# A change to a kernel

A Trainium2 kernel in Tile for eight cores. Each change is traced through the code before it is run; then its result is given, and at the end why.

## The inputs

From the reference program:

~~~python
D_MODEL = 1024
BATCH = 1
SEQ = 2048
DEPTH = 1
N_META = 16
D_MIX = D_MODEL
D_CONV = D_MIX // 2
CONV_HEADS = 8
CONV_WIDTH = 3
D_RET = D_MIX - D_CONV
RET_HEADS = 4
RET_HEAD_DIM = D_RET // RET_HEADS
CHUNK = 128
ROPE_BASE = 10000.0
EPS = 1e-6
N_PROJ = 8
kernel_name = "hymba_conv_retention_hybrid"
_drawn_inputs = setup_float32
def setup_float32(seed: int = 0) -> dict:
    key = jax.random.key(0)
    ks = jax.random.split(key, 8)
    x = jax.random.normal(ks[0], (BATCH, SEQ, D_MODEL), jnp.float32)
    meta = jax.random.normal(ks[1], (N_META, D_MODEL), jnp.float32)
    norm1_g = 1.0 + 0.02 * jax.random.normal(ks[2], (D_MODEL,), jnp.float32)
    w_in = jax.random.normal(ks[3], (D_MODEL, N_PROJ * D_CONV), jnp.float32) * D_MODEL ** -0.5
    conv_w = jax.random.normal(ks[4], (CONV_WIDTH, D_CONV), jnp.float32) * CONV_WIDTH ** -0.5
    ret_norm_g = 1.0 + 0.02 * jax.random.normal(ks[5], (D_RET,), jnp.float32)
    w_out = jax.random.normal(ks[6], (D_MIX, D_MODEL), jnp.float32) * D_MIX ** -0.5
    final_g = 1.0 + 0.02 * jax.random.normal(ks[7], (D_MODEL,), jnp.float32)
    return {"x": x, "meta": meta, "norm1_g": norm1_g, "w_in": w_in, "conv_w": conv_w,
            "ret_norm_g": ret_norm_g, "w_out": w_out, "final_g": final_g}
def setup_float32(seed=0):
    import zlib
    import numpy as np
    out = dict(_drawn_inputs(seed))
    spreads = {}
    factors = {'norm1_g': 2.678, 'ret_norm_g': 7.685, 'final_g': 2.863}
    for name, (base, spread) in spreads.items():
        noise = np.random.default_rng([zlib.crc32(name.encode()), seed]).standard_normal(out[name].shape)
        drawn = base * np.exp(spread * noise) if base else spread * noise
        out[name] = __import__('jax').numpy.asarray(drawn.astype(out[name].dtype))
    for name, factor in factors.items():
        out[name] = (out[name] * factor).astype(out[name].dtype)
    return out
def setup_inputs():
    return {k: jnp.asarray(v).astype(jnp.bfloat16) for k, v in setup_float32(0).items()}
~~~

## The kernel

This version passes the check below.

~~~python
from contextlib import ExitStack
import numpy as np
import concourse.bass as bass
import concourse.tile as tile
from concourse import mybir
from concourse.libnrt import (
    PhysicalAddress,
    get_dma_mask_from_physical,
    logical_to_physical_core_id,
)
BF = mybir.dt.bfloat16
F32 = mybir.dt.float32
ALU = mybir.AluOpType
ACT = mybir.ActivationFunctionType
ENG = mybir.EngineType
GROUPS = [list(range(8))]
NH, HD = 4, 128
NM = 16
EPS = 1e-6
T_K, T_Q, T_M, T_VA, T_VB, T_SA, T_SB, T_MASK, T_NB, T_0, T_N = 0, 4, 8, 9, 13, 17, 21, 25, 33, 41, 42
def input_shard_spec():
    return {"x": (None, ("core_a", "core_b", "hbm"), None)}
def _bf16(a):
    return np.asarray(a, dtype=np.float32).astype(mybir.dt.np(BF))
def _tables():
    lg = np.log(1.0 - 2.0 ** (-5.0 - np.arange(NH, dtype=np.float64)))
    half = HD // 2
    freqs = 1.0 / (10000.0 ** (np.arange(half, dtype=np.float64) / half))
    ang = np.arange(NM + 2048, dtype=np.float64)[:, None] * freqs[None, :]
    c, s = np.cos(ang), np.sin(ang)
    rot = np.concatenate([c, c, -s, s], axis=1)
    cT, sT = ([t[NM:].T.reshape(half, 8, 256).transpose(1, 0, 2) for t in (c, s)])
    rotT = np.concatenate([np.concatenate([cT, cT], axis=1), np.concatenate([-sT, sT], axis=1)], axis=2)
    i = np.arange(128, dtype=np.float64)[:, None]
    eye = np.eye(128)
    mask = (np.arange(128)[None, :] >= np.arange(128)[:, None]).astype(np.float64)
    quad = np.tile(np.eye(32), (4, 4))
    cst = np.concatenate([eye, mask, quad], axis=1)
    lG = 128 * lg
    t = np.zeros((8, 128, T_N))
    for r in range(8):
        t[r, :, T_K:T_K + 4] = np.exp((127 - i) * lg)
        t[r, :, T_Q:T_Q + 4] = np.exp((i - 127) * lg) * HD ** -0.5
        t[r, :16, T_M] = np.exp((15 - i[:16, 0]) * lg[r // 2] + 9 * lG[r // 2])
        t[r, :, T_VA:T_VA + 4] = np.exp((8 - 2 * r) * lG)
        t[r, :, T_VB:T_VB + 4] = np.exp((7 - 2 * r) * lG)
        t[r, :, T_SA:T_SA + 4] = np.exp((2 * r - 8) * lG)
        t[r, :, T_SB:T_SB + 4] = np.exp((2 * r - 7) * lG)
        t[r, :, T_MASK:T_MASK + 8] = (np.arange(8) < r)[None, :]
        if r:
            t[r, :, T_NB + r - 1] = 1.0
    t[0, :, T_0] = 1.0
    return _bf16(rot), _bf16(rotT), _bf16(cst), t.astype(np.float32)
def _to_rank0(arm):
    base = arm.logical - arm.logical % 8
    phys0 = logical_to_physical_core_id(base, arm.node_id_4, trn_type="TRN2")
    pa0 = PhysicalAddress.from_phys(phys0, node_id=arm.node_id_4)
    out = {}
    for r in range(1, 8):
        ph = logical_to_physical_core_id(base + r, arm.node_id_4, trn_type="TRN2")
        out[r] = get_dma_mask_from_physical(ph, phys0)
    return pa0, out
def kernel(tc, ins, outs):
    nc = tc.nc
    x, meta, w_in, conv_w = ins["x"], ins["meta"], ins["w_in"], ins["conv_w"]
    w_out, out = ins["w_out"], outs[0]
    rot_np, rotT_np, cst_np, tab_np = _tables()
    rot_d = nc.inline_tensor(rot_np, name="rot_table")
    rotT_d = nc.inline_tensor(rotT_np, name="rotT_table")
    cst_d = nc.inline_tensor(cst_np, name="cst_table")
    tab_d = nc.inline_tensor(tab_np, name="core_table")
    with (
        tc.sbuf_pool(name="sb", bufs=1) as sb,
        tc.sbuf_pool(name="wk", bufs=2) as wk,
        tc.psum_pool(name="ps", bufs=8) as ps,
        tc.manual_schedule(engines={ENG.PE, ENG.DVE, ENG.Activation, ENG.Pool, ENG.SP}),
    ):
        def psum(shape, dt, name):
            return ps.tile(shape, dt, name=name, tag="a")
        zero = sb.tile([128, 512], BF, name="zero")
        nc.vector.memset(zero[:], 0.0)
        mhalf = sb.tile([128, 8], F32, name="mhalf")
        nc.vector.memset(mhalf[:], -0.5)
        eps = sb.tile([128, 1], F32, name="eps")
        nc.vector.memset(eps[:], EPS)
        xmT = sb.tile([128, 8, 32], BF, name="xmT")
        nc.gpsimd.memset(xmT[:], 0.0)
        ones = sb.tile([128, 128], BF, name="ones")
        nc.vector.memset(ones[:], 1.0)
        xt = [sb.tile([128, 1024], BF, name=f"xt{c}") for c in range(2)]
        for c in range(2):
            nc.sync.dma_start(out=xt[c][:], in_=x[0, c * 128:(c + 1) * 128, :])
        cst = sb.tile([128, 384], BF, name="cst")
        ident, mask = cst[:, 0:128], cst[:, 128:256]
        fold = sb.tile([128, 128], F32, name="fold")
        vec = sb.tile([24, 128], BF, name="vec")
        nc.scalar.dma_start(out=vec[0:8, :], in_=ins["norm1_g"].rearrange("(a b) -> a b", b=128))
        nc.scalar.dma_start(out=cst[:, 0:128], in_=cst_d[:, 0:128])
        nc.scalar.preload_act_table(ACT.Silu)
        pid = nc.scalar.partition_id()
        tab = sb.tile([128, T_N], F32, name="tab")
        nc.scalar.dma_start(out=tab[:], in_=tab_d[bass.ds(pid, 1), :, :].rearrange("a p f -> p (a f)"))
        rot = sb.tile([128, 2, 256], BF, name="rot")
        mt = sb.tile([NM, 1024], BF, name="mt")
        nc.gpsimd.dma_start(out=mt[:], in_=meta[:, :])
        rotm = sb.tile([NM, 256], BF, name="rotm")
        nc.gpsimd.dma_start(out=rotm[:], in_=rot_d[0:NM, :])
        vec2 = sb.tile([16, 128], BF, name="vec2")
        nc.gpsimd.dma_start(out=vec2[0:4, :], in_=ins["ret_norm_g"].rearrange("(a b) -> a b", b=128))
        nc.gpsimd.dma_start(out=vec2[4:16, :], in_=conv_w.rearrange("k (a b) -> (k a) b", b=128))
        SL = {n: i for i, n in enumerate(["cx", "cb", "cc", "cg", "q", "k", "v", "rg"])}
        w = {}
        wd = []
        def wload(dst, src, back):
            d = nc.sync.dma_start(out=dst, in_=src)
            if len(wd) >= back:
                tc.add_manual_dep(
                    d.ins, wd[-back].ins.name,
                    mybir.DependencyInfo(mybir.DependencyClass.Sync, mybir.DependencyReason.DATA),
                    reason="few weight loads in flight")
            wd.append(d)
        wev = [sb.tile([128, 16, 512], BF, name=f"wev{i}") for i in range(2)]
        fg = sb.tile([128, 1024], BF, name="fg")
        wo = sb.tile([128, 8, 1024], BF, name="wo")
        for n in ["k", "v", "q", "cx", "cc", "cg", "cb", "rg"]:
            i = ["k", "v", "q", "cx"].index(n) if n in ("k", "v", "q", "cx") else None
            t = sb.tile([128, 8, 512], BF, name=f"w_{n}") if i is None else wev[i // 2][:, i % 2 * 8:i % 2 * 8 + 8, :]
            src = w_in[:, SL[n] * 512:SL[n] * 512 + 512].rearrange("(kt p) c -> p kt c", p=128)
            cuts = {"k": (0, 1, 2, 4, 6, 8), "v": (0, 2, 4, 8)}.get(n, (0, 4, 8))
            for lo, hi in zip(cuts, cuts[1:]):
                wload(t[:, lo:hi, :], src[:, lo:hi, :],
                      {"k": 5, "v": 4, "q": 3, "cx": 3, "cb": 3, "rg": 3}.get(n, 2))
            w[n] = t
        wo_src = w_out.rearrange("(kt p) c -> p kt c", p=128)
        for h in range(4):
            wload(wo[:, 2 * h:2 * h + 2, :], wo_src[:, 2 * h:2 * h + 2, :], 3)
        wload(fg[:], ins["final_g"].rearrange("(a b) -> a b", a=1).broadcast_to([128, 1024]), 3)
        fgq = sb.tile([128, 256], BF, name="fgq")
        for h in range(4):
            nc.sync.dma_start(
                out=fgq[h * 32:h * 32 + 32, :],
                in_=ins["final_g"][h * 256:h * 256 + 256].rearrange("(a b) -> a b", a=1).broadcast_to([32, 256]))
        xr = [sb.tile([128, 256], BF, name=f"xr{q}") for q in range(2)]
        for q in range(2):
            for h in range(4):
                nc.sync.dma_start(out=xr[q][h * 32:h * 32 + 32, :],
                                  in_=x[0, 128 + q * 32:160 + q * 32, h * 256:h * 256 + 256])
        pw = psum([128, 512], F32, "pw")
        for _ in range(7):
            nc.tensor.matmul(pw[:], zero[:, 0:128], zero[:], start=True, stop=True)
        def invrms(ms, rows, name):
            r = sb.tile([128, 1], F32, name=name)
            nc.vector.tensor_scalar(ms[:rows], ms[:rows], EPS, None, ALU.add)
            nc.gpsimd.tensor_tensor(r[:rows], ms[:rows], mhalf[:rows, 0:1], ALU.pow)
            return r
        g1 = sb.tile([128, 8], F32, name="g1")
        xRa = [sb.tile([128, 3, 128], BF, name=f"xRa{c}") for c in range(2)]
        xRb = [sb.tile([128, 5, 128], BF, name=f"xRb{c}") for c in range(2)]
        xT = sb.tile([128, 8, 260], BF, name="xT")
        rs = [None, None]
        ms = [wk.tile([128, 1], F32, name=f"ms{c}") for c in range(2)]
        def square(c):
            junk = wk.tile([128, 1024], BF, name="junk", tag="junk")
            nc.scalar.activation(junk[:], xt[c][:], ACT.Square, scale=1.0 / 32, accum_out=ms[c][:])
            rs[c] = invrms(ms[c], 128, f"rx{c}")
        def tposed(c):
            if c == 0:
                pv = psum([128, 8], BF, "pv")
                nc.tensor.transpose(pv[:], vec[0:8, :], ident[0:8, 0:8])
                nc.vector.tensor_copy(g1[:], pv[:])
            pa = psum([128, 3, 128], BF, "pta")
            pb_ = psum([128, 5, 128], BF, "ptb")
            for k in range(8):
                nc.tensor.transpose(pa[:, k, :] if k < 3 else pb_[:, k - 3, :],
                                    xt[c][:, k * 128:(k + 1) * 128], ident)
            for k in range(3):
                nc.scalar.activation(xRa[c][:, k, :], pa[:, k, :], ACT.Copy, scale=g1[:, k:k + 1])
            nc.vector.tensor_tensor(xRb[c][:], pb_[:], g1[:, 3:8].unsqueeze(2).broadcast_to([128, 5, 128]), ALU.mult)
        tposed(0)
        tposed(1)
        nc.scalar.dma_start(out=rot[:], in_=rot_d[bass.ds(pid * 256 + NM, 256), :].rearrange("(c p) f -> p c f", c=2))
        square(0)
        junk = wk.tile([128, 1024], BF, name="junk", tag="junk")
        mm = wk.tile([128, 1], F32, name="mm")
        nc.vector.scalar_tensor_tensor(junk[:NM], mt[:], 1.0 / 1024, mt[:], ALU.mult, ALU.mult, accum_out=mm[:NM])
        rm = invrms(mm, NM, "rm")
        square(1)
        nc.scalar.dma_start(out=cst[:, 128:384], in_=cst_d[:, 128:384])
        rotT = sb.tile([128, 2, 256], BF, name="rotT")
        nc.scalar.dma_start(out=rotT[:].rearrange("p a b -> p (a b)"),
                            in_=rotT_d[bass.ds(pid, 1), :, :].rearrange("a p f -> p (a f)"))
        tkq = []
        for c in range(2):
            t = sb.tile([128, 8], F32, name=f"tkq{c}")
            nc.vector.tensor_scalar(t[:], tab[:, T_K:T_K + 8], rs[c][:], None, ALU.mult)
            tkq.append(t)
        epsq = []
        for c in range(2):
            e = sb.tile([128, 4], F32, name=f"epsq{c}")
            nc.vector.tensor_tensor(e[:], tkq[c][:, 4:8], tkq[c][:, 4:8], ALU.mult)
            nc.vector.reciprocal(e[:], e[:])
            nc.vector.tensor_scalar(e[:], e[:], EPS, None, ALU.mult)
            epsq.append(e)
        def proj_tok(c, n, p=None, ks=range(8)):
            if p is None:
                p = psum([128, 512], F32, f"pj_{n}")
            for k in ks:
                nc.tensor.matmul(p[:], xRa[c][:, k, :] if k < 3 else xRb[c][:, k - 3, :], w[n][:, k, :],
                                 start=(k == 0), stop=(k == 7))
            return p
        def rotary(raw, rows, nh, tb, dst):
            t2 = wk.tile([128, 4, 128], BF, name="t2")
            cb = tb[:rows, 0:128].unsqueeze(1).broadcast_to([rows, nh, 128])
            nc.vector.tensor_tensor(dst[:rows, 0:nh], raw[:rows, 0:nh], cb, ALU.mult)
            for a, b in ((0, 64), (64, 0)):
                sbt = tb[:rows, 128 + a:192 + a].unsqueeze(1).broadcast_to([rows, nh, 64])
                nc.vector.tensor_tensor(t2[:rows, 0:nh, a:a + 64], raw[:rows, 0:nh, b:b + 64], sbt, ALU.mult)
            nc.vector.tensor_tensor(dst[:rows, 0:nh], dst[:rows, 0:nh], t2[:rows, 0:nh], ALU.add)
        kz, vv, vs, qT = [], [], [], []
        def key(c, p):
            sc = tkq[c][:, 0:4]
            raw = wk.tile([128, 4, 128], BF, name="raw")
            for h in range(NH):
                nc.scalar.activation(raw[:, h, :], p[:, h * 128:(h + 1) * 128], ACT.Copy, scale=sc[:, h:h + 1])
            d = sb.tile([128, 4, 128], BF, name=f"kz{c}")
            rotary(raw, 128, 4, rot[:, c, :], d)
            kz.append(d)
        def proj_q(c, p=None, heads=range(NH)):
            if p is None:
                p = psum([128, 4, 128], F32, "pq")
            for h in heads:
                for k in range(8):
                    nc.tensor.matmul(p[:, h, :], w["q"][:, k, h * 128:(h + 1) * 128],
                                     xRa[c][:, k, :] if k < 3 else xRb[c][:, k - 3, :],
                                     start=(k == 0), stop=(k == 7))
            return p
        def query(c, p):
            raw = wk.tile([128, 4, 128], BF, name="raw")
            sw = wk.tile([128, 4, 128], BF, name="sw")
            nc.scalar.copy(raw[:], p[:])
            nc.scalar.copy(sw[0:64], p[64:128])
            nc.scalar.copy(sw[64:128], p[0:64])
            tt = nc.vector.tensor_tensor
            t = sb.tile([128, 4, 128], BF, name=f"qT{c}")
            tb = [rotT[:, i, c * 128:c * 128 + 128].unsqueeze(1).broadcast_to([128, 4, 128]) for i in range(2)]
            tt(t[:], raw[:], tb[0], ALU.mult)
            tt(sw[:], sw[:], tb[1], ALU.mult)
            tt(t[:], t[:], sw[:], ALU.add)
            qT.append(t)
        def val(c, p):
            d = sb.tile([128, 4, 128], BF, name=f"vv{c}")
            nc.scalar.activation(d[:].rearrange("p a b -> p (a b)"), p[:], ACT.Copy, scale=rs[c][:])
            vv.append(d)
        def val_scaled(c):
            d2 = sb.tile([128, 4, 128], BF, name=f"vs{c}")
            col = T_VA if c == 0 else T_VB
            nc.vector.tensor_tensor(d2[:], vv[c][:], tab[:, col:col + 4].unsqueeze(2).broadcast_to([128, 4, 128]),
                                    ALU.mult)
            vs.append(d2)
        xn = wk.tile([NM, 1024], BF, name="xn", bufs=1)
        nc.vector.tensor_scalar(xn[:], mt[:], rm[:NM], None, ALU.mult)
        pk2 = [None, None]
        for k in range(0, 8, 2):
            for c in range(2):
                pk2[c] = proj_tok(c, "k", pk2[c], (k, k + 1))
        key(0, pk2[0])
        key(1, pk2[1])
        wm = sb.tile([128, 8, 192], BF, name="wm")
        nc.scalar.copy(wm[:, :, 0:128], w["k"][:, :, bass.ds((pid // 2) * 128, 128)])
        nc.scalar.copy(wm[:, :, 128:192], w["v"][:, :, bass.ds(pid * 64, 64)])
        pv3 = [None, None]
        for k in range(0, 4, 2):
            for c in range(2):
                pv3[c] = proj_tok(c, "v", pv3[c], (k, k + 1))
        pm = psum([128, 8, NM], BF, "pm")
        for k in range(8):
            nc.tensor.transpose(pm[:, k, :], xn[:, k * 128:(k + 1) * 128], ident[:NM, :NM])
        for c in range(2):
            proj_tok(c, "v", pv3[c], range(4, 8))
            val(c, pv3[c])
        nc.vector.tensor_tensor(xmT[:, :, 0:NM], pm[:], g1[:].unsqueeze(2).broadcast_to([128, 8, NM]), ALU.mult)
        nc.vector.tensor_copy(xT[:, :, 2:4], xmT[:, :, 14:16])
        dg = sb.tile([128, 2, 128], BF, name="dg")
        for c in range(2):
            nc.vector.tensor_scalar(dg[:, c, :], ident, rs[c][:], None, ALU.mult)
        val_scaled(0)
        val_scaled(1)
        pk = psum([128, 192], F32, "pk")
        for k in range(8):
            rows_ = slice(k % 4 * 32, k % 4 * 32 + 32)
            nc.tensor.matmul(pk[rows_, :], xmT[:, k, :], wm[:, k, :], start=(k < 4), stop=(k >= 4))
        part = wk.tile([128, 192], BF, name="part")
        nc.scalar.copy(part[:], pk[:])
        pb = psum([128, 256], F32, "pb")
        nc.tensor.matmul(pb[:], ones[:], dg[:].rearrange("p a b -> p (a b)"), start=True, stop=True)
        pq0 = proj_q(0, None, (0, 1))
        pk = psum([128, 192], F32, "pk")
        nc.tensor.matmul(pk[:NM, :], cst[:, 256:256 + NM], part[:], start=True, stop=True)
        proj_q(0, pq0, (2, 3))
        rawm = wk.tile([128, 1, 128], BF, name="rawm")
        nc.scalar.activation(rawm[:NM, 0, :], pk[:NM, 0:128], ACT.Copy, scale=tab[:NM, T_M:T_M + 1])
        vm = sb.tile([NM, 64], BF, name="vm")
        nc.scalar.copy(vm[:], pk[:NM, 128:192])
        km = sb.tile([128, 1, 128], BF, name="km")
        rrow = sb.tile([128, 256], BF, name="rrow")
        nc.scalar.copy(rrow[:], pb[:])
        rotary(rawm, NM, 1, rotm, km)
        for c in range(2):
            cols = slice(4 + c * 128, 132 + c * 128)
            for src, k0, nk in ((xRa[c], 0, 3), (xRb[c], 3, 5)):
                nc.vector.tensor_tensor(
                    xT[:, k0:k0 + nk, cols], src[:],
                    rrow[:, c * 128:c * 128 + 128].unsqueeze(1).broadcast_to([128, nk, 128]), ALU.mult)
        nc.vector.tensor_copy(xT[:, :, 0:2], xT[:, :, 258:260])
        V = sb.tile([128, 576], BF, name="V")
        Vall = sb.tile([128, 8, 576], BF, name="Vall")
        ulall = sb.tile([128, 8, 8], BF, name="ulall")
        xch = ExitStack()
        cs = xch.enter_context(tc.collective(replica_groups=GROUPS, shared_outs=[Vall[:], ulall[:]], sems=2))
        pu = [psum([128, 4, 128], F32, f"pu{c}") for c in range(2)]
        for c in range(2):
            for h in range(NH):
                nc.tensor.matmul(pu[c][:, h, :], kz[c][:, h, :], vs[c][:, h, :], start=True, stop=True)
        UA = sb.tile([128, 512], BF, name="UA")
        nc.scalar.copy(UA[:], pu[0][:].rearrange("p a b -> p (a b)"))
        pum = psum([128, 64], F32, "pum")
        nc.tensor.matmul(pum[:], km[:NM, 0, :], vm[:], start=True, stop=True)
        nc.scalar.copy(V[:, 512:576], pum[:])
        nc.vector.tensor_tensor(V[:, 0:512], pu[1][:].rearrange("p a b -> p (a b)"), UA[:], ALU.add)
        n_v = cs.remote_dma_broadcast_einops(Vall[:], V[:], remote_sem=cs.sems[0], repeat="R p f -> S p R f")
        query(0, pq0)
        pv2 = psum([128, 16], BF, "pv2")
        nc.tensor.transpose(pv2[:], vec2[:], ident[0:16, 0:16])
        pq1 = proj_q(1)
        gv = sb.tile([128, 16], F32, name="gv")
        nc.vector.tensor_copy(gv[:], pv2[:])
        nc.gpsimd.tensor_copy(fold[:], cst[:, 256:384])
        gw = sb.tile([128, 4, 128], BF, name="gw")
        nc.gpsimd.tensor_copy(gw[:], gv[:, 0:4].unsqueeze(2).broadcast_to([128, 4, 128]))
        def proj_cols(n, bs, lo, hi, mid=None):
            p = psum([128, len(bs), hi - lo], F32, f"pc_{n}")
            for i, b in enumerate(bs):
                if mid and i == 1:
                    mid()
                for k in range(8):
                    nc.tensor.matmul(p[:, i, :], w[n][:, k, b * 128:(b + 1) * 128], xT[:, k, lo:hi],
                                     start=(k == 0), stop=(k == 7))
            return p
        def proj_span(n, t0_, nt, mid=None):
            return proj_cols(n, range(4), 4 + t0_, 4 + t0_ + nt, mid)
        u = sb.tile([128, 4, 260], BF, name="u")
        cxs = sb.tile([128, 4, 260], BF, name="cxs")
        kT, sc = [], []
        pairs_b = ((0, 1), (2, 3))
        span = ((0, 132), (132, 260))
        def conv_cx(bs, c):
            lo, hi = span[c]
            p = proj_cols("cx", bs, lo, hi)
            nc.scalar.copy(cxs[:, bs[0]:bs[1] + 1, lo:hi], p[:])
        def conv_cc(bs, c):
            lo, hi = span[c]
            o = slice(bs[0], bs[1] + 1)
            p = proj_cols("cc", bs, lo, hi)
            nc.vector.tensor_tensor(u[:, o, lo:hi], p[:], cxs[:, o, lo:hi], ALU.mult)
        def key_t(c):
            pT = psum([128, 4, 128], BF, "pT")
            for h in range(NH):
                nc.tensor.transpose(pT[:, h, :], kz[c][:, h, :], ident)
            t = sb.tile([128, 4, 128], BF, name=f"kT{c}")
            nc.scalar.copy(t[:], pT[:])
            kT.append(t)
        def score(c):
            p = psum([128, 4, 128], F32, "psc")
            for h in range(NH):
                nc.tensor.matmul(p[:, h, :], kT[c][:, h, :], qT[c][:, h, :], start=True, stop=True)
            t = sb.tile([128, 4, 128], BF, name=f"sc{c}")
            nc.vector.tensor_tensor(t[:], p[:], mask.unsqueeze(1).broadcast_to([128, 4, 128]), ALU.mult)
            sc.append(t)
        cv = sb.tile([128, 4, 256], BF, name="cv")
        tap = [[sb.tile([128, 2, 128], F32, name=f"tap{k}{i}") for i in range(2)] for k in range(3)]
        first = (2, 0)
        def conv_taps(bs, c):
            for b in bs:
                for k in range(3):
                    f = first[c]
                    lo = 2 + 128 * c + f + k
                    nc.scalar.activation(tap[k][bs[0] // 2][:, b - bs[0], f:128], u[:, b, lo:lo + 128 - f], ACT.Copy,
                                         scale=gv[:, 4 + 4 * k + b:5 + 4 * k + b])
        def conv_sum(bs, c):
            f = first[c]
            t = [tap[k][bs[0] // 2][:, :, f:128] for k in range(3)]
            nc.gpsimd.tensor_tensor(t[0], t[0], t[1], ALU.add)
            nc.gpsimd.tensor_tensor(cv[:, bs[0]:bs[1] + 1, 128 * c + f:128 * c + 128], t[0], t[2], ALU.add)
        def halo():
            tt = nc.gpsimd.tensor_tensor
            hm = wk.tile([128, 8, 8], F32, name="hm")
            tt(hm[:], ulall[:], tab[:, T_NB:T_NB + 8].unsqueeze(2).broadcast_to([128, 8, 8]), ALU.mult)
            for n in (4, 2, 1):
                tt(hm[:, 0:n], hm[:, 0:n], hm[:, n:2 * n], ALU.add)
            ue = wk.tile([128, 4, 4], F32, name="ue")
            nc.gpsimd.tensor_copy(ue[:, :, 2:4], u[:, :, 4:6])
            nc.gpsimd.tensor_scalar(ue[:, :, 0:2], u[:, :, 2:4], tab[:, T_0:T_0 + 1], None, ALU.mult)
            tt(ue[:, :, 0:2], ue[:, :, 0:2], hm[:, 0, :].rearrange("p (a b) -> p a b", b=2), ALU.add)
            h3 = [wk.tile([128, 4, 2], F32, name=f"h3{k}") for k in range(3)]
            for k in range(3):
                tt(h3[k][:], ue[:, :, k:k + 2], gv[:, 4 + 4 * k:8 + 4 * k].unsqueeze(2).broadcast_to([128, 4, 2]),
                   ALU.mult)
            tt(h3[0][:], h3[0][:], h3[1][:], ALU.add)
            tt(cv[:, :, 0:2], h3[0][:], h3[2][:], ALU.add)
        sg = sb.tile([128, 4, 256], BF, name="sg")
        def conv_silu(t0_, nt):
            p = proj_span("cg", t0_, nt)
            nc.scalar.activation(sg[:, :, t0_:t0_ + nt], p[:], ACT.Silu)
        acc = sb.tile([128, 512], F32, name="acc")
        def add_state(r):
            a = acc[:].rearrange("p (a b) -> p a b", b=64)
            nc.vector.scalar_tensor_tensor(a, Vall[:, r, 0:512].rearrange("p (a b) -> p a b", b=64),
                                           tab[:, T_MASK + r:T_MASK + r + 1],
                                           Vall[:, :, 512:576] if r == 0 else a, ALU.mult, ALU.add)
        S = [sb.tile([128, 4, 128], BF, name=f"S{c}") for c in range(2)]
        def scaled(c):
            col = T_SA if c == 0 else T_SB
            nc.vector.tensor_tensor(S[c][:], Sin if c == 0 else SB[:], tab[:, col:col + 4].unsqueeze(2).broadcast_to([128, 4, 128]),
                                    ALU.mult)
        SB = wk.tile([128, 4, 128], F32, name="SB", bufs=1)
        pO = [None, None]
        def inner(c):
            pO[c] = psum([128, 4, 128], F32, "pO")
            for h in range(NH):
                nc.tensor.matmul(pO[c][:, h, :], sc[c][:, h, :], vv[c][:, h, :], start=(h == 0), stop=False)
        def cross(c):
            for h in range(NH):
                nc.tensor.matmul(pO[c][:, h, :], qT[c][:, h, :], S[c][:, h, :], start=False, stop=(h == 3))
        mv, gr, gn, on = [], [], [], []
        def stats(c):
            st = wk.tile([128, 4, 6], F32, name="st")
            m = wk.tile([128, 4, 2], F32, name="mv")
            for h in range(NH):
                nc.vector.bn_stats(st[:, h, :], pO[c][:, h, :])
            for h in range(NH):
                nc.vector.bn_aggr(m[:, h, :], st[:, h, :])
            r = wk.tile([128, 4], F32, name="gr")
            nc.vector.tensor_tensor(r[:].unsqueeze(2), m[:, :, 1:2], epsq[c][:].unsqueeze(2), ALU.add)
            nc.gpsimd.tensor_tensor(r[:], r[:], mhalf[:, 0:4], ALU.pow)
            mv.append(m)
            gr.append(r)
        shift = []
        def gsum(c):
            n = wk.tile([128, 4], F32, name="gn")
            nc.vector.scalar_tensor_tensor(n[:].unsqueeze(2), mv[c][:, :, 0:1], -1.0, gr[c][:].unsqueeze(2),
                                           ALU.mult, ALU.mult)
            shift.append(n)
        def gnorm(c):
            n = shift[c]
            t = sb.tile([128, 4, 128], BF, name=f"on{c}")
            for h in range(NH):
                nc.scalar.activation(t[:, h, :], pO[c][:, h, :], ACT.Identity, bias=n[:, h:h + 1],
                                     scale=gr[c][:, h:h + 1])
            on.append(t)
        mixT = sb.tile([128, 8, 256], BF, name="mixT")
        evA, evB = [t[:].rearrange("p (r a) b -> p r (a b)", a=2) for t in wev]
        def conv_gate(t0_, nt):
            ts = slice(t0_, t0_ + nt)
            nc.vector.tensor_tensor(sg[:, :, ts], cv[:, :, ts], sg[:, :, ts], ALU.mult)
        def conv_out(t0_, nt):
            p = proj_span("cb", t0_, nt)
            ts = slice(t0_, t0_ + nt)
            nc.vector.tensor_tensor(mixT[:, 0:4, ts], p[:], sg[:, :, ts], ALU.mult)
        def ret_t(c):
            pR = psum([128, 4, 128], BF, "pR")
            for h in range(NH):
                nc.tensor.transpose(pR[:, h, :], on[c][:, h, :], ident)
            t = sb.tile([128, 4, 128], BF, name=f"rt{c}")
            nc.vector.tensor_tensor(t[:], pR[:], gw[:], ALU.mult)
            return t
        def ret_gate(t0_, nt):
            p = proj_span("rg", t0_, nt)
            t = wk.tile([128, 4, nt], BF, name="srg")
            nc.scalar.activation(t[:], p[:], ACT.Silu)
            return t
        def ret_out(rt, srg, t0_, nt):
            o0 = t0_ % 128
            nc.vector.tensor_tensor(mixT[:, 4:8, t0_:t0_ + nt], rt[:, :, o0:o0 + nt], srg[:], ALU.mult)
        def outp_mm(py, ks, hs=(0, 1)):
            for h in hs:
                for k in ks:
                    nc.tensor.matmul(py[h][:], mixT[:, k, 0:128], wo[:, k, h * 512:(h + 1) * 512],
                                     start=(k == 0), stop=(k == 7))
        def outp_norm(py):
            sy = wk.tile([128, 2], F32, name="sy")
            y = [wk.tile([128, 512], F32, name=f"y{h}", bufs=1) for h in range(2)]
            for h in range(2):
                nc.vector.tensor_tensor(y[h][:], py[h][:], xt[0][:, h * 512:h * 512 + 512], ALU.add)
                jy = wk.tile([128, 512], BF, name="jy", tag="junk")
                nc.scalar.activation(jy[:], y[h][:], ACT.Square, scale=1.0 / 32, accum_out=sy[:, h:h + 1])
                if h == 0:
                    s0 = wk.tile([128, 1], F32, name="s0")
                    nc.gpsimd.tensor_scalar(s0[:], sy[:, 0:1], EPS, None, ALU.add)
            r = wk.tile([128, 1], F32, name="ry")
            nc.gpsimd.tensor_tensor(s0[:], s0[:], sy[:, 1:2], ALU.add)
            nc.gpsimd.tensor_tensor(r[:], s0[:], mhalf[:, 0:1], ALU.pow)
            gsum(1)
            for h in range(2):
                nc.vector.tensor_tensor(y[h][:], y[h][:], fg[:, h * 512:h * 512 + 512], ALU.mult)
            def finish(h):
                for i in range(2):
                    c0 = h * 512 + i * 256
                    nc.vector.tensor_scalar(evA[:, 0, c0:c0 + 256], y[h][:, i * 256:i * 256 + 256], r[:], None,
                                            ALU.mult)
            return finish
        class Out32:
            def __init__(self, q):
                self.q, self.xr = q, xr[q] if q < 2 else None
                self.p, self.done = None, 0
            def mm(self, ks=range(8)):
                q = self.q
                if self.p is None:
                    self.p = self.y = psum([128, 256], F32, "py")
                    if self.xr is None:
                        for h in range(4):
                            nc.tensor.matmul(self.p[h * 32:h * 32 + 32, :], ident[:, q * 32:q * 32 + 32],
                                             xt[1][:, h * 256:(h + 1) * 256], start=True, stop=False)
                for k in ks:
                    self.done += 1
                    for h in range(4):
                        nc.tensor.matmul(self.p[h * 32:h * 32 + 32, :], mixT[:, k, 128 + q * 32:160 + q * 32],
                                         wo[:, k, h * 256:(h + 1) * 256],
                                         start=(self.done == 1 and self.xr is not None), stop=(self.done == 8))
            def weigh(self):
                if self.xr is not None:
                    self.y = wk.tile([128, 256], F32, name="yr")
                    nc.vector.tensor_tensor(self.y[:], self.p[:], self.xr[:], ALU.add)
                self.yf = wk.tile([128, 256], F32, name="yfq")
                nc.vector.tensor_tensor(self.yf[:], self.y[:], fgq[:], ALU.mult)
            def square(self):
                self.sy = wk.tile([128, 1], F32, name="syq")
                jy = wk.tile([128, 256], BF, name="jy", tag="junk")
                nc.scalar.activation(jy[:], self.y[:], ACT.Square, scale=1.0 / 32, accum_out=self.sy[:])
            def norm(self):
                t = psum([128, 1], F32, "pss")
                nc.tensor.matmul(t[:], fold[:], self.sy[:], start=True, stop=True)
                r = wk.tile([128, 1], F32, name="rq")
                nc.scalar.activation(r[:], t[:], ACT.Sqrt, bias=eps[:])
                nc.vector.reciprocal(r[:], r[:])
                o = sb.tile([128, 256], BF, name=f"oB{self.q}")
                nc.vector.tensor_scalar(o[:], self.yf[:], r[:], None, ALU.mult)
                qs = slice(self.q * 32, self.q * 32 + 32)
                moves.append((pairs[4 + self.q],
                              [(evB[qs, :, h * 256:h * 256 + 256], o[h * 32:h * 32 + 32, :]) for h in range(4)],
                              evB[qs], rows[1][qs],
                              [(rows[1][qs, 0, :].rearrange("p (h f) -> h p f", h=4), o[:])]))
        Sin = acc[:].rearrange("p (a b) -> p a b", b=128)
        for bs in pairs_b:
            conv_cx(bs, 0)
        conv_cc(pairs_b[0], 0)
        cs.wait_inc(cs.sems[0], n_v, acquire=[Vall[:]])
        add_state(0)
        conv_cc(pairs_b[1], 0)
        ul = sb.tile([128, 4, 2], BF, name="ul")
        nc.vector.tensor_copy(ul[:], u[:, :, 0:2])
        n_u = cs.remote_dma_broadcast_einops(ulall[:], ul[:].rearrange("p a b -> p (a b)"), remote_sem=cs.sems[1],
                                             repeat="R p f -> S p R f")
        key_t(0)
        for r in range(1, 3):
            add_state(r)
        query(1, pq1)
        for r in range(3, 5):
            add_state(r)
        for bs in pairs_b:
            conv_cx(bs, 1)
        score(0)
        for bs in pairs_b:
            conv_taps(bs, 0)
        cs.wait_inc(cs.sems[1], n_u, acquire=[ulall[:]])
        xch.close()
        for r in range(5, 7):
            add_state(r)
        scaled(0)
        halo()
        for bs in pairs_b:
            conv_sum(bs, 0)
        for bs in pairs_b:
            conv_cc(bs, 1)
        conv_silu(0, 128)
        key_t(1)
        pcb = proj_span("cb", 0, 128)
        inner(0)
        cross(0)
        nc.vector.tensor_tensor(SB[:], Sin, UA[:].rearrange("p (a b) -> p a b", b=128), ALU.add)
        scaled(1)
        for bs in pairs_b:
            conv_taps(bs, 1)
        conv_sum(pairs_b[0], 1)
        stats(0)
        score(1)
        conv_gate(0, 128)
        gsum(0)
        nc.vector.tensor_tensor(mixT[:, 0:4, 0:128], pcb[:], sg[:, :, 0:128], ALU.mult)
        conv_sum(pairs_b[1], 1)
        srg = ret_gate(0, 128)
        gnorm(0)
        inner(1)
        cross(1)
        conv_silu(128, 64)
        py = [psum([128, 512], F32, f"py{h}") for h in range(2)]
        outp_mm(py, range(4), (0,))
        rt = ret_t(0)
        ret_out(rt, srg, 0, 128)
        outp_mm(py, range(4), (1,))
        stats(1)
        outp_mm(py, range(4, 6))
        outp_mm(py, range(6, 8))
        rows = out[0, :, :].rearrange("(r c p) f -> c p r f", r=8, c=2)
        def gather(cc, moves):
            for arm in tc.SwitchCoreId([ENG.Pool, ENG.SP], n=512):
                rank = arm.logical % 8
                pa0, masks = _to_rank0(arm)
                close = {r for r in masks if masks[r] == 0xFFFF}
                if rank == 0:
                    cc.wait_entry_barrier(synchronizes=[evA[:, 1:8], evB[:, 1:8]])
                    for pair_, _, slots, dst, own in moves:
                        for dst_, src in own:
                            nc.sync.dma_start(out=dst_, in_=src)
                        for sem, ranks in zip(pair_, (close, set(masks) - close)):
                            lo, hi = min(ranks), max(ranks) + 1
                            assert ranks == set(range(lo, hi))
                            cc.wait_inc(sem, sum(bin(masks[r]).count("1") for r in ranks),
                                        acquire=[slots[:, lo:hi]])
                            nc.sync.dma_start(out=dst[:, lo:hi], in_=slots[:, lo:hi])
                else:
                    for pair_, pieces, _, _, _ in moves:
                        sem = pair_[0 if rank in close else 1].sem
                        cc.remote_dma_fused([bass.RemoteDMATransfer(
                            dma_engine_mask=masks[rank],
                            pieces=[([src], [bass.Dst(to[:, rank], rid=pa0.rid, pnc=pa0.pnc, write_sem=sem)])
                                    for to, src in pieces])])
        with tc.collective(replica_groups=GROUPS, shared_outs=[evA[:, 1:8], evB[:, 1:8]], sems=16) as cc:
            pairs = [cc.sems[2 * i:2 * i + 2] for i in range(8)]
            qc = [slice(h * 256, h * 256 + 256) for h in range(4)]
            own_a = [(rows[0][:, 0, hh], evA[:, 0, hh]) for hh in (slice(0, 512), slice(512, 1024))]
            moves = [(pairs[h], [(evA[:, :, qc[h]], evA[:, 0, qc[h]])], evA[:, :, qc[h]], rows[0][:, :, qc[h]],
                      own_a if h == 0 else []) for h in range(4)]
            finish = outp_norm(py)
            gnorm(1)
            finish(0)
            finish(1)
            conv_gate(128, 64)
            conv_out(128, 64)
            srg = ret_gate(128, 64)
            conv_silu(192, 64)
            rt = ret_t(1)
            ret_out(rt, srg, 128, 64)
            conv_gate(192, 64)
            srg = ret_gate(192, 64)
            ret_out(rt, srg, 192, 64)
            nc.scalar.preload_act_table(ACT.Sqrt)
            b = [Out32(q) for q in range(4)]
            b[0].mm()
            b[0].weigh()
            b[0].square()
            b[1].mm()
            b[1].weigh()
            pcb = proj_span("cb", 192, 64, b[0].norm)
            b[1].square()
            nc.vector.tensor_tensor(mixT[:, 0:4, 192:256], pcb[:], sg[:, :, 192:256], ALU.mult)
            b[1].norm()
            b[2].mm((4, 5, 6, 7, 0, 1, 2, 3))
            b[2].square()
            b[2].weigh()
            b[3].mm((4, 5, 6, 7))
            b[2].norm()
            b[3].mm((0, 1, 2, 3))
            b[3].square()
            b[3].weigh()
            b[3].norm()
            gather(cc, moves)
~~~

## The check

Each version is built for the chip and then run in the instruction-level simulator with its race detector on. The run must end, and the outputs must be finite and agree with the reference within bounds. A version can fail by a data race, a semaphore race, a deadlock, NaN or inf, wrong values, a read of memory that it has not written, or a refusal by the build. The simulator fills memory that was never written with NaN and refuses most reads of bytes that still belong to an earlier tile. Tile gives a tile its slot at its first write; tiles of one tag take their slots in the order in which the code first writes them, while other ready work may be reordered; a deadlock over slots is found when the kernel is built.

## Change 1, to the kernel above

~~~diff
--- before.py
+++ after.py
@@ -10,6 +10,7 @@
 )
 BF = mybir.dt.bfloat16
 F32 = mybir.dt.float32
+F32R = mybir.dt.float32r
 ALU = mybir.AluOpType
 ACT = mybir.ActivationFunctionType
 ENG = mybir.EngineType
@@ -85,6 +86,9 @@
         nc.vector.memset(eps[:], EPS)
         xmT = sb.tile([128, 8, 32], BF, name="xmT")
         nc.gpsimd.memset(xmT[:], 0.0)
+        syq = [sb.tile([128, 2], F32R, name=f"syq{q}") for q in range(4)]
+        for t in syq:
+            nc.vector.memset(t[:].bitcast(F32), 0.0)
         ones = sb.tile([128, 128], BF, name="ones")
         nc.vector.memset(ones[:], 1.0)
         xt = [sb.tile([128, 1024], BF, name=f"xt{c}") for c in range(2)]
@@ -92,7 +96,7 @@
             nc.sync.dma_start(out=xt[c][:], in_=x[0, c * 128:(c + 1) * 128, :])
         cst = sb.tile([128, 384], BF, name="cst")
         ident, mask = cst[:, 0:128], cst[:, 128:256]
-        fold = sb.tile([128, 128], F32, name="fold")
+        fold = sb.tile([128, 128], F32R, name="fold")
         vec = sb.tile([24, 128], BF, name="vec")
         nc.scalar.dma_start(out=vec[0:8, :], in_=ins["norm1_g"].rearrange("(a b) -> a b", b=128))
         nc.scalar.dma_start(out=cst[:, 0:128], in_=cst_d[:, 0:128])
@@ -164,13 +168,13 @@
             nc.scalar.activation(junk[:], xt[c][:], ACT.Square, scale=1.0 / 32, accum_out=ms[c][:])
             rs[c] = invrms(ms[c], 128, f"rx{c}")
         def tposed(c):
-            if c == 0:
-                pv = psum([128, 8], BF, "pv")
-                nc.tensor.transpose(pv[:], vec[0:8, :], ident[0:8, 0:8])
-                nc.vector.tensor_copy(g1[:], pv[:])
             pa = psum([128, 3, 128], BF, "pta")
             pb_ = psum([128, 5, 128], BF, "ptb")
             for k in range(8):
+                if c == 0 and k == 3:
+                    pv = psum([128, 8], BF, "pv")
+                    nc.tensor.transpose(pv[:], vec[0:8, :], ident[0:8, 0:8])
+                    nc.vector.tensor_copy(g1[:], pv[:])
                 nc.tensor.transpose(pa[:, k, :] if k < 3 else pb_[:, k - 3, :],
                                     xt[c][:, k * 128:(k + 1) * 128], ident)
             for k in range(3):
@@ -187,20 +191,11 @@
         square(1)
         nc.scalar.dma_start(out=cst[:, 128:384], in_=cst_d[:, 128:384])
         rotT = sb.tile([128, 2, 256], BF, name="rotT")
-        nc.scalar.dma_start(out=rotT[:].rearrange("p a b -> p (a b)"),
-                            in_=rotT_d[bass.ds(pid, 1), :, :].rearrange("a p f -> p (a f)"))
         tkq = []
         for c in range(2):
             t = sb.tile([128, 8], F32, name=f"tkq{c}")
             nc.vector.tensor_scalar(t[:], tab[:, T_K:T_K + 8], rs[c][:], None, ALU.mult)
             tkq.append(t)
-        epsq = []
-        for c in range(2):
-            e = sb.tile([128, 4], F32, name=f"epsq{c}")
-            nc.vector.tensor_tensor(e[:], tkq[c][:, 4:8], tkq[c][:, 4:8], ALU.mult)
-            nc.vector.reciprocal(e[:], e[:])
-            nc.vector.tensor_scalar(e[:], e[:], EPS, None, ALU.mult)
-            epsq.append(e)
         def proj_tok(c, n, p=None, ks=range(8)):
             if p is None:
                 p = psum([128, 512], F32, f"pj_{n}")
@@ -268,6 +263,8 @@
         wm = sb.tile([128, 8, 192], BF, name="wm")
         nc.scalar.copy(wm[:, :, 0:128], w["k"][:, :, bass.ds((pid // 2) * 128, 128)])
         nc.scalar.copy(wm[:, :, 128:192], w["v"][:, :, bass.ds(pid * 64, 64)])
+        nc.scalar.dma_start(out=rotT[:].rearrange("p a b -> p (a b)"),
+                            in_=rotT_d[bass.ds(pid, 1), :, :].rearrange("a p f -> p (a f)"))
         pv3 = [None, None]
         for k in range(0, 4, 2):
             for c in range(2):
@@ -332,6 +329,13 @@
         pv2 = psum([128, 16], BF, "pv2")
         nc.tensor.transpose(pv2[:], vec2[:], ident[0:16, 0:16])
         pq1 = proj_q(1)
+        epsq = []
+        for c in range(2):
+            e = sb.tile([128, 4], F32, name=f"epsq{c}")
+            nc.vector.tensor_tensor(e[:], tkq[c][:, 4:8], tkq[c][:, 4:8], ALU.mult)
+            nc.vector.reciprocal(e[:], e[:])
+            nc.vector.tensor_scalar(e[:], e[:], EPS, None, ALU.mult)
+            epsq.append(e)
         gv = sb.tile([128, 16], F32, name="gv")
         nc.vector.tensor_copy(gv[:], pv2[:])
         nc.gpsimd.tensor_copy(fold[:], cst[:, 256:384])
@@ -533,14 +537,14 @@
                 self.yf = wk.tile([128, 256], F32, name="yfq")
                 nc.vector.tensor_tensor(self.yf[:], self.y[:], fgq[:], ALU.mult)
             def square(self):
-                self.sy = wk.tile([128, 1], F32, name="syq")
+                self.sy = syq[self.q]
                 jy = wk.tile([128, 256], BF, name="jy", tag="junk")
-                nc.scalar.activation(jy[:], self.y[:], ACT.Square, scale=1.0 / 32, accum_out=self.sy[:])
+                nc.scalar.activation(jy[:], self.y[:], ACT.Square, scale=1.0 / 32, accum_out=self.sy[:, 0:1])
             def norm(self):
-                t = psum([128, 1], F32, "pss")
+                t = psum([128, 2], F32, "pss")
                 nc.tensor.matmul(t[:], fold[:], self.sy[:], start=True, stop=True)
                 r = wk.tile([128, 1], F32, name="rq")
-                nc.scalar.activation(r[:], t[:], ACT.Sqrt, bias=eps[:])
+                nc.scalar.activation(r[:], t[:, 0:1], ACT.Sqrt, bias=eps[:])
                 nc.vector.reciprocal(r[:], r[:])
                 o = sb.tile([128, 256], BF, name=f"oB{self.q}")
                 nc.vector.tensor_scalar(o[:], self.yf[:], r[:], None, ALU.mult)
~~~

### Trace

1. The hunks in order.
   - `F32R = mybir.dt.float32r` is a new name.
   - Four tiles `syq{q}`, [128, 2] F32R in `sb`, are each zeroed by a VectorE memset through `bitcast(F32)`.
   - `fold` becomes F32R, with the same shape and bytes.
   - In `tposed(0)` the `pv` transpose and the `g1` copy move from before the data transposes to between k=2 and k=3. PSUM tag "a" is touched.
   - The `rotT` load moves down the ACT stream, after the two `wm` copies. Its tile() call stays.
   - The `epsq` block moves down, after `proj_q(1)`.
   - `square` writes column 0 of `syq[q]`. `norm` multiplies two columns into a [128, 2] PSUM tile and reads column 0.

2. Names. `syq` is assigned in the kernel body before `class Out32` is defined, and `self.sy = syq[self.q]` runs with q = 0..3 on a list of four. The loop variable in `for t in syq` is reassigned by later loops, and the helpers that use `t` assign their own. `F32R` is at module level. `epsq` is read only in `stats`, first called after `cross(0)`, well after the new block. No name is missing.

3. First write order in `tposed(0)`. `pw` takes the first slot by its matmuls. Now `pa` is written at k=0, `pv` at k=3, then `pb_` at k=3 just after. `pb_` was requested before `pv` but is written after it. Could that disturb a slot? A slot is given at the first write, and all eight are available at that point: `pw`, `pa`, `pv`, `pb_` make four. `tposed(1)` adds two, making six. The two `pk2` tiles make eight. The ninth, `pv3[0]`, needs a release, and `pw` has no reader after its seven matmuls, so its slot can be freed without waiting on later code. `pv3[1]` needs another: `pa`, `pv` and `pb_` are freed by ACT copies and VectorE operations issued before that. No cycle forms.

4. Does an engine wait on itself across the move? VectorE meets `tensor_copy(g1[:], pv[:])`, then the `xRb` multiply reading `g1[:, 3:8]`. ACT meets the three `xRa` copies reading `g1[:, k:k+1]`. Both come after the `g1` write in code order. PE emits k=0,1,2, `pv`, k=3..7 with no dependence on `g1`. The transpose into `pv` reads `vec` and `ident`, both loaded by earlier DMAs. PE never waits for VectorE here, so the chain runs forward.

5. Could the `pv` transpose harm `pa`? The Trainium skill's PSUM page says that a transpose of 2-byte elements clears the bits of its bank and overwrites, never accumulating. `pa` holds finished transposes, and `pv` has its own padded bank. Only bits of `pv`'s bank change, and `pb_` starts afterwards in a third bank. [128, 8] BF has an even count, so each pair fills a word.

6. `rotT`. The DMA is the only writer: `nc.scalar.dma_start(out=rotT[:]...`. Its source index uses `pid`, assigned far earlier. The only reader is `query`, through `tb = [rotT[:, i, ...]...]`, first called as `query(0, pq0)` after the broadcast, later in the text than the new load. Tile therefore sees the write before the read and puts a wait on VectorE. On ACT the load now sits behind the `wm` copies, which wait for the k and v weights; those come from SP, whose loads take no data from ACT. Each wait in this chain is met by earlier work. The move only delays the load.

7. `epsq`. Inputs are `tkq[c][:, 4:8]`, written by the block above it and never overwritten. `stats(0)` reads `epsq[0]` later on the same engine, and Tile adds the same-engine wait. The block's VectorE neighbours are the `query(0)` operations above and the `gv` copy below. Can it stall there? Its inputs are long finished, so it runs at once. The `V` sum that feeds the exchange comes before it in VectorE order and is not held.

8. `syq` contents. The matmul reads `self.sy[:]`, both columns. Column 1 is written only by the memset, as 0.0. Column 0 is zeroed, then overwritten by `accum_out=self.sy[:, 0:1]`. Would the accumulator output add to old contents? The old code gave it a fresh tile with no memset and passed, which with NaN in unwritten memory means the output is a plain write; even an add would start from zero. Nothing unwritten is read.

9. Order of memset against activation. They run on VectorE and ACT. `bitcast` is taken on the tile's access pattern, so the access stays with the tile and Tile can record it. The memsets are among the first VectorE instructions and depend on nothing, while `square` follows the whole retention path. Each `syq[q]` is used once, so the dropped rotation of two `wk` buffers leaves no reuse hazard.

10. Is the float32r matmul legal? Operands: `fold` [128, 128] F32R stationary, `syq` [128, 2] F32R moving, so both dtypes match. The output is F32 [128, 2], inside a bank, 128 partitions. `fold` is produced by `nc.gpsimd.tensor_copy(fold[:], cst[:, 256:384])`, SBUF to SBUF with a cast on output; no PSUM operand is involved. Column 0 is produced as F32R by ACT. Column 1 is produced by a memset seen as F32. Would a builder check demand a float32r producer for that column? The Trainium skill does not say, and the printed code does not show such a check. Whether an F32R accumulator output is accepted is likewise not stated. It is a 4-byte type, so alignment holds. This stays the open doubt.

11. Values. `fold` holds `quad`, zeros and ones, exact in any reduced format. `sy` is a sum of squares over 256 columns per partition, and reduced matmul precision would put a small relative error on the mean, halved by the square root. The output is bf16, so that is below its rounding. `t[:, 0:1]` keeps the wanted column, and `eps` is unchanged as bias.

12. PSUM and SBUF. `pss` at 8 bytes still takes one bank of tag "a". Its lifetime, written by PE and read by one ACT instruction, is as it was. SBUF grows by four small padded tiles less two removed ones, which is negligible.

13. Weighing. All moved blocks still precede their readers, and the slot order change meets free banks. The riskiest new access is the matmul reading `self.sy[:]` with its second column; its content is closed by `nc.vector.memset(t[:].bitcast(F32), 0.0)`. The remaining risk is a build refusal over float32r producers, which no printed line supports. The even column count and the memset through F32 fit the type's use. The forecast is a pass.

Verdict before the run: it passes the check (chance of passing: 77 in 100).

### Result

The version was refused by the build.

~~~text
ValueError: Not accumulating in float32! This might be a precision bug. Fix or silence `with nc.allow_low_precision(reason=...):`
~~~

## Trying a fix

The message refuses an accumulation whose output is not float32, and names no line. Step 10 left this point open. In `square`, `accum_out=self.sy[:, 0:1]` writes `syq[q]`, which change 1 declares as F32R; the passing version used an F32 tile there. The other accumulator outputs, `ms`, `mm` and the `sy` of `outp_norm`, are F32, and the matmul in `norm` writes an F32 PSUM tile, so `square` is the likely origin. The repair tried here accumulates in true F32 and still gives the matmul F32R operands. Viewing only the output as F32 would feed unrounded values to the matmul. Making `syq` plain F32 and converting both columns with one copy, as `fold` is converted, keeps the one matmul form and leaves no F32R tile written through a view.

~~~diff
--- before.py
+++ after.py
@@ -87,7 +87,7 @@
         xmT = sb.tile([128, 8, 32], BF, name="xmT")
         nc.gpsimd.memset(xmT[:], 0.0)
-        syq = [sb.tile([128, 2], F32R, name=f"syq{q}") for q in range(4)]
+        syq = [sb.tile([128, 2], F32, name=f"syq{q}") for q in range(4)]
         for t in syq:
-            nc.vector.memset(t[:].bitcast(F32), 0.0)
+            nc.vector.memset(t[:], 0.0)
         ones = sb.tile([128, 128], BF, name="ones")
         nc.vector.memset(ones[:], 1.0)
@@ -538,7 +538,9 @@
                 nc.vector.tensor_tensor(self.yf[:], self.y[:], fgq[:], ALU.mult)
             def square(self):
-                self.sy = syq[self.q]
+                sf = syq[self.q]
+                self.sy = wk.tile([128, 2], F32R, name="syr")
                 jy = wk.tile([128, 256], BF, name="jy", tag="junk")
-                nc.scalar.activation(jy[:], self.y[:], ACT.Square, scale=1.0 / 32, accum_out=self.sy[:, 0:1])
+                nc.scalar.activation(jy[:], self.y[:], ACT.Square, scale=1.0 / 32, accum_out=sf[:, 0:1])
+                nc.vector.tensor_copy(self.sy[:], sf[:])
             def norm(self):
                 t = psum([128, 2], F32, "pss")
~~~

Every accumulator output is then F32, and both matmul operands are F32R tiles filled by a tensor copy. The new copy waits on VectorE for an ACT square whose inputs come from earlier work, so no cycle forms. `syr` rotates over two slots, each read by one matmul before its reuse. Both columns are written. What remains is a hidden build rule on the float32r matmul or on a VectorE copy into that type; the error from rounding is small. Chance of passing: 86 in 100.

The patched version passed the check.

The run confirms that accumulating in F32 and converting afterwards satisfies the build and keeps the values within bounds; the patched version was not run on a chip. The patch cures the fault for the check and keeps the float32r matmul. It gives up the direct path from ACT to PE, since each `norm` matmul now also waits for a VectorE copy. The memset hunk was not tested alone, nor was the statement that viewing only the output as F32 would feed unrounded values.

## Why change 1 failed

The deciding rule is the builder's, and it comes from the message: the accumulator output of an activation must be float32 unless the code allows otherwise. Before the change, `self.sy = wk.tile([128, 1], F32, name="syq")` protected the call, and the float32 matmul read that tile without any conversion.

On a chip. The build refuses this version, so no program exists and nothing reaches a chip.

The trace in hindsight. Step 10 stopped short. It reached the right question, whether "an F32R accumulator output is accepted", but met it only with "It is a 4-byte type, so alignment holds" and left it as "the open doubt". Alignment is a different question from accumulation precision. Step 13 then called the matmul's read of `self.sy[:]` the riskiest new access, where the accumulator write was, narrowed the remaining risk to "a build refusal over float32r producers" and did not mention the accumulator, and its forecast of a pass was wrong.

The printed code was enough to raise the suspicion, because `accum_out=self.sy[:, 0:1]` was the only accumulator output whose dtype the diff changed. Step 11 itself spoke of reduced matmul precision for the same operand. The printed code does not state the builder's rule, so only the message settles it. The patched version then showed that the matmul takes its F32R operands once the sum is formed in F32.

The count in step 3 holds: `pw`, `pa`, `pv`, `pb_`, two more from `tposed(1)` and two `pk2` make eight, so `pv3[0]` is the ninth tile of tag "a".

To carry over. When a change moves a tile to float32r, check every activation that writes it with `accum_out`: the builder refuses an activation's accumulator output that is not float32 unless it stands inside `allow_low_precision`, and its four-byte size does not exempt it. Accumulating in F32 and copying into the float32r tile meets the rule.
